# A change to a kernel

A Trainium2 kernel in raw Bass. Each change is traced through the code before it is run; then its result is given, and at the end why.

## The inputs

From the reference program:

~~~python
D_MODEL = 1024
BATCH = 1
SEQ = 1024
DEPTH = 2
A_HEADS = 8
A_HEAD_DIM = 64
A_WIDTH = A_HEADS * A_HEAD_DIM
IDX_HEADS = 8
IDX_DIM = 64
TOPK_MAX = 256
Q_BLOCK = 128
REL_BUCKETS = 32
REL_MAX_DIST = 128
B_HEADS = 4
B_KEY_DIM = 64
B_VAL_DIM = 128
B_KEY_WIDTH = B_HEADS * B_KEY_DIM
B_VAL_WIDTH = B_HEADS * B_VAL_DIM
GATE_RANK = 16
GATE_NORMALIZER = 16.0
GLA_CHUNK = 64
LRU_WIDTH = D_MODEL
LRU_BLOCKS = 4
LRU_BLOCK_DIM = LRU_WIDTH // LRU_BLOCKS
CONV_WIDTH = 4
LRU_C = 8.0
EPS = 1e-6
N_EVEN = (DEPTH + 1) // 2
N_ODD = DEPTH // 2
EVEN_SPLIT_SIZES = (
    A_WIDTH, A_WIDTH, A_WIDTH, A_WIDTH,
    IDX_HEADS * IDX_DIM, IDX_DIM, IDX_HEADS,
    B_KEY_WIDTH, B_KEY_WIDTH, B_VAL_WIDTH,
    B_VAL_WIDTH, GATE_RANK,
)
EVEN_IN = sum(EVEN_SPLIT_SIZES)
MIX_WIDTH_EVEN = A_WIDTH + B_VAL_WIDTH
kernel_name = "hybrid_dsa_gla_rglru_sandwich"
_drawn_inputs = setup_inputs
def setup_inputs(seed: int = 0) -> dict:
    key = jax.random.key(seed)
    ks = jax.random.split(key, 20)
    f32 = jnp.float32
    def nrm(k, shape, scale):
        return jax.random.normal(k, shape, f32) * scale
    u = jax.random.uniform(ks[16], (N_ODD, LRU_WIDTH), f32, 0.9, 0.999)
    a0 = u ** (1.0 / LRU_C)
    return {
        'x': nrm(ks[0], (BATCH, SEQ, D_MODEL), 1.0),
        'rel_bias': nrm(ks[1], (REL_BUCKETS, A_HEADS), 0.2),
        'pre_norm': 1.0 + nrm(ks[2], (DEPTH, D_MODEL), 0.05),
        'post_norm': 1.0 + nrm(ks[3], (DEPTH, D_MODEL), 0.05),
        'even_w_in': nrm(ks[4], (N_EVEN, D_MODEL, EVEN_IN), D_MODEL ** -0.5),
        'even_gate_w2': nrm(ks[5], (N_EVEN, GATE_RANK, B_KEY_WIDTH), GATE_RANK ** -0.5),
        'even_gate_b2': nrm(ks[6], (N_EVEN, B_KEY_WIDTH), 0.1),
        'even_w_out': nrm(ks[7], (N_EVEN, MIX_WIDTH_EVEN, D_MODEL), MIX_WIDTH_EVEN ** -0.5),
        'odd_w_in': nrm(ks[8], (N_ODD, D_MODEL, 2 * LRU_WIDTH), D_MODEL ** -0.5),
        'odd_conv_w': nrm(ks[9], (N_ODD, CONV_WIDTH, LRU_WIDTH), CONV_WIDTH ** -0.5),
        'odd_conv_b': nrm(ks[10], (N_ODD, LRU_WIDTH), 0.02),
        'odd_w_a': nrm(ks[11], (N_ODD, LRU_BLOCKS, LRU_BLOCK_DIM, LRU_BLOCK_DIM), LRU_BLOCK_DIM ** -0.5),
        'odd_b_a': nrm(ks[12], (N_ODD, LRU_WIDTH), 0.02),
        'odd_w_x': nrm(ks[13], (N_ODD, LRU_BLOCKS, LRU_BLOCK_DIM, LRU_BLOCK_DIM), LRU_BLOCK_DIM ** -0.5),
        'odd_b_x': nrm(ks[14], (N_ODD, LRU_WIDTH), 0.02),
        'odd_lambda': jnp.log(a0) - jnp.log1p(-a0),
        'odd_w_out': nrm(ks[15], (N_ODD, LRU_WIDTH, D_MODEL), LRU_WIDTH ** -0.5),
    }
def setup_inputs(seed=0):
    import zlib
    import numpy as np
    out = dict(_drawn_inputs(seed))
    spreads = {}
    factors = {'rel_bias': 3.087, 'odd_b_a': 22.387, 'odd_b_x': 8.0}
    for name, (base, spread) in spreads.items():
        noise = np.random.default_rng([zlib.crc32(name.encode()), seed]).standard_normal(out[name].shape)
        drawn = base * np.exp(spread * noise) if base else spread * noise
        out[name] = __import__('jax').numpy.asarray(drawn.astype(out[name].dtype))
    for name, factor in factors.items():
        out[name] = (out[name] * factor).astype(out[name].dtype)
    return out
~~~

## The kernel

This version passes the check below. Parts that the changes do not touch are left out, as marked.

~~~python
# ... lines 1 to 4 stand in the diff
from concourse import mybir
F32 = mybir.dt.float32
F32R = mybir.dt.float32r
BF16 = mybir.dt.bfloat16
I32 = mybir.dt.int32
ALU = mybir.AluOpType
ACT = mybir.ActivationFunctionType
P = 128
T = 1024
D = 1024
NT = T // P
KD = D // P
HALF = 512
A_HEADS, A_DIM = 8, 64
PAIRS = A_HEADS // 2
TOPK = 256
B_HEADS, B_KEY, B_VAL = 4, 64, 128
CHUNK = 64
NCH = T // CHUNK
RANK = 16
BUCKETS, MAX_DIST = 32, 128
NEAR = 2 * P
LRU_BLOCKS = 4
EPS = 1e-6
LRU_C = 8.0
NEG = -3.0e38
AQ, AK, AV, AG = 0, 512, 1024, 1536
# ... lines 32 to 40 stand in the diff
class Tally:
    def __init__(self, sem):
        self.sem, self.n = sem, 0
# ... lines 44 to 48 left out
def rounds(eng, count, *per_round):
    bases = [t.n for t, _ in per_round]
    with eng.Fori(0, count) as i:
# ... lines 52 to 56 left out
def build(nc, x, rel_bias, pre_norm, post_norm, even_w_in, even_gate_w2, gate_b2, even_w_out,
          odd_w_in, odd_channels, odd_w_a, odd_w_x, odd_w_out, near_buckets, out):
    ctx = ExitStack()
    KB = 1024
    BASE = 16512
    R0, R1, R2, R3 = BASE, BASE + 64 * KB, BASE + 128 * KB, BASE + 168 * KB
    R4 = R3 + 39424
    def at(name, shape, dt, offset):
        return nc.alloc_sbuf_tensor_at(name, shape, dt, offset=offset)
    def dram(name, shape):
        return nc.dram_tensor(name, shape, F32).ap()
    def sem(name):
        return ctx.enter_context(nc.semaphore(name))
# ... lines 70 to 99 left out
    for qb in QBS:
# ... lines 101 to 104 left out
    nearm = at("nearm", [P, NT, NEAR], BF16, R3 + (o1 + 3 * P) * 4)
    v = at("v", [P, NT, A_HEADS * A_DIM], F32, R3 + (o1 + 3 * P) * 4 + 4 * KB)
    def score_of(qb):
        return score[:, sc_off[qb]:sc_off[qb] + (qb + 1) * P]
    def mask_of(qb):
        return score_of(qb) if qb in QBS else low_mask[:, qb * P:(2 * qb + 1) * P]
# ... lines 111 to 115 left out
    SM = R1 + 62 * KB + 256
    cand = at("cand", [P, 6], I32, SM)
# ... lines 118 to 126 stand in the diff
    g_n0 = at("g_n0", [P, T], F32, R1 + 44 * KB)
    g_n1 = at("g_n1", [P, T], F32, R1 + 40 * KB)
    g_c = at("g_c", [P, T], F32, R2 + 20 * KB)
    kn = at("kn", [P, 2, 2, P], F32, R1 + 44 * KB)
    g_d = at("g_d", [P, T], F32, R1 + 32 * KB)
    gjunk = at("gjunk", [P, B_HEADS, B_VAL], BF16, R2 + 19 * KB)
    reset = at("reset", [P, T], BF16, R2 + 16 * KB)
    tri = at("tri", [P, P], I32, R2 + 18 * KB)
    tri_f = at("tri_f", [P, P], F32, R2 + 18 * KB + 512)
    att = at("att", [P, 2, B_HEADS, P], F32, R2 + 32 * KB)
    state = at("state", [P, 4, 2, B_VAL], F32, R2 + 36 * KB)
    g_st = at("g_st", [P, 2, B_HEADS * B_VAL], F32, R1 + 32 * KB)
    qkH = [at("qkH0", [P, 2, T], F32R, R1 + 16 * KB), at("qkH1", [P, 2, T], F32R, R2 + 16 * KB)]
# ... lines 140 to 202 left out
    C_AV, C_BV, C_BQK, C_AG, C_BG, C_PAIR, C_WOE, C_ODD, C_WOO = 4, 8, 12, 16, 20, 24, 32, 40, 56
# ... lines 204 to 222 left out
    def last_product(c):
        if c < C_AV:
            return nth_product("first", FIRST.index((c, 1)))
        if c < C_BQK:
            i, n = divmod(c - C_AV, 4)
            return nth_product(("av", "bv")[i], n // 2, NT - 1)
        if c < C_AG:
            return nth_product("bqk", BQK_ORDER[c - C_BQK], 1)
# ... lines 231 to 233 left out
    def before_in_slot(c):
        return c - 4 if c < C_BQK else (c - 4 if c < C_BQK + 2 else c - 2)
# ... lines 236 to 243 stand in the diff
        if n % 3 == 2:
            INDEXED.append(("av", 0, n // 3))
# ... lines 246 to 251 left out
    rms_ready, h_ready, h_turned, hh_done, hl_done = (sem(n) for n in ("rms_ready", "h_ready", "h_turned", "hh_done", "hl_done"))
    proj_full, proj_high, proj_free = sem("proj_full"), sem("proj_high"), sem("proj_free")
# ... lines 254 to 259 stand in the diff
    gla_const, ln_ready, cum_ready, exp_ready, decs_ready = (sem(n) for n in ("gla_const", "ln_ready", "cum_ready", "exp_ready", "decs_ready"))
    kn_full, kn_ready, att_full, att_ready, u_full, st_ready, o_full, o_out, gla_norm, gla_scaled = (
        sem(n) for n in ("kn_full", "kn_ready", "att_full", "att_ready", "u_full", "st_ready", "o_full", "o_out", "gla_norm", "gla_scaled"))
# ... lines 263 to 285 left out
        sem(n) for n in ("gate_full", "gate_sig", "decay_done", "tanh_done", "ratio_done", "mult_done", "y_done"))
    x2_in, o2_out = [sem("x2_in0"), sem("x2_in1")], [sem("o2_out0"), sem("o2_out1")]
    ys_hi, ys_lo, mix2_full, post2_rms, post2_done, x2_ready = (sem(n) for n in ("ys_hi", "ys_lo", "mix2_full", "post2_rms", "post2_done", "x2_ready"))
    dve_step, act_step, pool_step, pe_step = sem("dve_step"), sem("act_step"), sem("pool_step"), sem("pe_step")
# ... lines 290 to 292 left out
    ODD_BANK = [0, 1, 6, 7]
# ... lines 294 to 299 left out
    ATT_BANK, O_BANK = 2, 4
    S_BANK = [2, 4]
    IX_BANK = [2, 4, 6]
    TURN_BANK = [1, 6]
# ... lines 304 to 312 left out
        qb = n % NT
# ... lines 314 to 326 left out
    for a, count in enumerate([4, 4, 2, 2, 2, 2, 4, 4] + [2] * 16):
# ... lines 328 to 335 left out
    def _(sp):
# ... lines 337 to 399 left out
        def load_a_gate(p, hf):
            if p == 1:
                sp.wait_ge(mask_ready, len(QBS))
            else:
                sp.wait_ge(out_done, (p - 1) * NT + 4 * (hf + 1))
            cols = slice(hf * HALF, (hf + 1) * HALF)
            sp.dma_start(a_gate[:, cols], gate_d[p, :, cols]).then_inc(a_gate_in[hf], 16)
# ... lines 407 to 412 left out
        for hf in range(2):
# ... lines 414 to 419 left out
        for hf in range(2):
# ... lines 421 to 492 left out
    def _(pool):
        def low(c):
            pool.wait_ge(w_hi, c + 1)
            if C_WOE <= c < C_ODD:
                k = c - C_WOE
                pool.tensor_tensor(woL[:, k, :], raw_row[:, c % 2, :], woH[:, k, :].bitcast(F32), ALU.subtract).then_inc(w_lo, 1)
            elif c >= C_WOO:
                k = c - C_WOO
                pool.tensor_tensor(w2oL[k][:, :], raw_row[:, c % 2, :], w2oH[k][:, :].bitcast(F32), ALU.subtract).then_inc(w_lo, 1)
            elif c >= C_ODD:
                s = (c - C_ODD) % 3
                pool.tensor_tensor(w_slot_L[s][:, :, :], raw[:, c % 2, :, :], w_slot_H[s][:, :, :].bitcast(F32), ALU.subtract).then_inc(w_lo, 1)
# ... lines 505 to 510 stand in the diff
        pool.wait_ge(pool_step, 1)
        pool.affine_select(out=ident[:, :], in_=ident[:, :], compare_op=ALU.not_equal, fill=1.0, base=0,
# ... lines 513 to 515 left out
        for c in range(4):
            low(c)
        pool.wait_ge(mixed_hi, 1)
        pool.tensor_tensor(mxL[:, :, :], rawm[:, :, :], mxH[:, :, :].bitcast(F32), ALU.subtract).then_inc(mixed_lo, 1)
        low(4)
        low(5)
        for n, qb in enumerate(QBS):
            pool.wait_ge(acc_done, A_HEADS * (n + 1))
            diag = score_of(qb)[:, qb * P:(qb + 1) * P]
            pool.affine_select(out=diag, in_=diag, compare_op=ALU.is_ge, fill=NEG, base=0,
                               pattern=[[-1, P]], channel_multiplier=1).then_inc(diag_done, 1)
            if n in (1, 2):
                low(C_AV + 1 + n)
            if n == 0:
                pool.memset(low_mask[:, :], 0.0).then_inc(pool_step, 1)
                pool.wait_ge(pool_step, 2)
                for b in range(2):
                    pool.affine_select(out=mask_of(b), in_=mask_of(b), compare_op=ALU.is_ge, fill=NEG, base=b * P,
                                       pattern=[[-1, (b + 1) * P]], channel_multiplier=1).then_inc(mask_low, 1)
# ... lines 535 to 542 stand in the diff
        pool.wait_ge(pool_step, 4)
        pool.memset(reset[:, 0:T:CHUNK], 0.0).then_inc(gla_const, 1)
        pool.affine_select(out=tri_f[:, :], in_=tri_f[:, :], compare_op=ALU.is_gt, fill=1.0, base=0,
                           pattern=[[-1, P]], channel_multiplier=1).then_inc(pool_step, 1)
        pool.wait_ge(pool_step, 5)
        pool.memset(tri_f[0:64, 64:P], 0.0).then_inc(pool_step, 1)
        pool.wait_ge(pool_step, 6)
# ... lines 550 to 562 stand in the diff
            gn = g_back[t // 4][:, t % 4, :].rearrange("p (h n) -> p h n", h=B_HEADS)
            rs = grstd[:, t * B_HEADS:(t + 1) * B_HEADS].unsqueeze(2).to_broadcast([P, B_HEADS, B_VAL])
            pool.tensor_tensor(gn, gn, rs, ALU.mult).then_inc(gla_scaled, 1)
        def near_bias(n, e):
            p, qb = divmod(n, NT)
# ... lines 568 to 571 left out
            elif p:
                pool.wait_ge(s_masked[1], n - NT + 1)
            dst = mask_of(qb)[:, (qb + 1) * P - w:]
            pool.tensor_tensor(dst, nearm[:, qb, NEAR - w:NEAR], near[:, p % 2 * 2 + e, NEAR - w:NEAR], ALU.add).then_inc(near_ready, 1)
        def near_first(n):
            if n in QBS:
                pool.wait_ge(mask_ready, QBS.index(n) + 1)
# ... lines 579 to 597 left out
        for t in range(1, NT):
# ... lines 599 to 604 left out
            pool.tensor_tensor(msL[:, t % 2, :, :], mixT[:, :, t * P:(t + 1) * P], msH[:, t % 2, :, :].bitcast(F32),
                               ALU.subtract).then_inc(ms_lo, 1)
        def low_gates(n):
            pool.wait_ge(gw_hi, n + 1)
            pool.tensor_tensor(gwL[:, :, :, :], gw_raw[:, :, :, :], gwH[:, :, :, :].bitcast(F32), ALU.subtract).then_inc(gw_lo, 1)
# ... lines 610 to 618 left out
    def _(act):
        def high(c):
# ... lines 621 to 632 left out
            if c >= C_ODD:
# ... lines 634 to 636 left out
                if i >= 3:
                    act.wait_ge(odd_full, ODD_HALVES.index((i - 3, 1)) + 1)
# ... lines 639 to 643 left out
        steps = Tally(act_step)
        def own(ins):
            steps(ins)
            act.wait_ge(act_step, steps.n)
        def square(t, tile, ss, junk):
            own(act.activation(junk[:, :], tile, ACT.Square, accum_out=ss[:, t:t + 1]))
        def root(t, ss, done):
            act.activation(rms[:, t:t + 1], ss[:, t:t + 1], ACT.Sqrt, bias=epst, scale=1.0 / D).then_inc(done, 1)
# ... lines 652 to 668 left out
        def high_first(q):
            c, hf = FIRST[q]
            cols = slice(hf * HALF, (hf + 1) * HALF)
            act.wait_ge(proj_full, q + 1)
            if c < C_AV:
                act.wait_ge(h_ready, c + 1)
                act.activation(iqH[:, c, cols], ps[:, q % 2, :], ACT.Copy).then_inc(proj_high, 1)
            else:
                act.activation(iwblr[0:A_HEADS, cols], ps[64:64 + A_HEADS, q % 2, :], ACT.Copy)
                act.activation(iwblr[IW_BLR_AT:IW_BLR_AT + RANK, cols], ps[IW_BLR_AT:IW_BLR_AT + RANK, q % 2, :], ACT.Copy)
                act.activation(ikH[0:64, cols], ps[0:64, q % 2, :], ACT.Copy).then_inc(proj_high, 1)
# ... lines 680 to 703 left out
        for q in range(3, 2 * N_IQ):
            high_first(q)
            if q == 3:
# ... lines 707 to 709 left out
                act.dma_start(bias_d, brow[:, :].unsqueeze(1).to_broadcast([A_HEADS, P, 3 * P])).then_inc(bias_out, 16)
# ... lines 711 to 714 left out
        def relus(qb, c):
            banks, w = pieces((qb + 1) * P)
            for e in range(2):
                n = QBS.index(qb) * A_HEADS + 2 * c + e
# ... lines 719 to 724 left out
        def values_out(name, s, t):
            q = nth_product(name, s, t)
# ... lines 727 to 732 stand in the diff
                relus(a, b)
            else:
                values_out(name, a, b)
            if i in (7, 11):
                high(C_AV + 2 + (i == 11))
        for c in (8, 9):
# ... lines 739 to 748 stand in the diff
            for hf in range(2):
                act.wait_ge(proj_full, nth_product("gate", pr, hf) + 1)
                act.activation(g_l[:, hf * HALF:(hf + 1) * HALF], ps[:, GATE_BANK(pr, hf), :], ACT.Identity,
                               bias=b2[:, pr:pr + 1]).then_inc(proj_copied, 1)
        act.wait_ge(proj_copied, copy_count("gate", 1, 1))
        for t in range(NT):
# ... lines 755 to 759 left out
            if t == 2:
                own(act.activation(g_n0[:, :], g_n0[:, :], ACT.Exp, scale=-1.0))
            if t == 3:
                own(act.activation(g_n1[:, :], g_n1[:, :], ACT.Exp, scale=-1.0))
            if t == 4:
# ... lines 765 to 770 stand in the diff
            act.wait_ge(cum_ready, 2 * pr + 1)
            act.activation(g_a[:, :], g_c[:, :], ACT.Exp, scale=1.0 / 16).then_inc(exp_ready, 1)
            act.activation(g_b[:, :], g_c[:, :], ACT.Exp, scale=-1.0 / 16).then_inc(exp_ready, 1)
            act.wait_ge(cum_ready, 2 * pr + 2)
            act.activation(g_d[:, :], g_d[:, :], ACT.Exp, scale=-1.0 / 16).then_inc(exp_ready, 1)
        for n, i in enumerate(BQK_ORDER):
            for hf in range(2):
# ... lines 778 to 783 stand in the diff
        def keys_out(t):
            act.wait_ge(kn_full, t + 1)
# ... lines 786 to 788 left out
        def gla_result(u):
# ... lines 790 to 796 left out
            for h in range(B_HEADS):
                ins = act.activation(gjunk[:, h, :], ps[:, O_BANK + h % 2, h // 2 * B_VAL:(h // 2 + 1) * B_VAL], ACT.Square,
                                     accum_out=gssq[:, u * B_HEADS + h:u * B_HEADS + h + 1])
            ins.then_inc(o_out, 1)
        for i in range(16):
# ... lines 802 to 804 left out
            if c > C_AG:
                act.wait_ge(gate_out[hf], 16 * (c - C_AG))
# ... lines 807 to 815 left out
                if i == gla_at(t)[0]:
                    keys_out(t)
# ... lines 818 to 828 stand in the diff
            act.activation(qkH[p % 2][:, j, hf * HALF:(hf + 1) * HALF], ps[:, PAIR_BANK(p, f), :], ACT.Copy,
                           scale=LOGIT_SCALE[j]).then_inc(proj_high, 1)
        def exponent(n, e):
            i, c, w = buffer_of(n, e), column_of(n, e), (n % NT + 1) * P
            act.wait_ge(max_ready[e], n + 1)
            act.activation(prob[:, i, 0:w], prob[:, i, 0:w], ACT.Exp, bias=nmx[:, c:c + 1],
                           accum_out=lsum[:, c:c + 1]).then_inc(exp_done[e], 1)
# ... lines 836 to 846 left out
        for a in range(NW + 2):
# ... lines 848 to 861 left out
            if a == 30:
# ... lines 863 to 865 left out
                act.activation(lam_e, lam_e, ACT.Exp, scale=-1.0).then_inc(lam_1, 1)
# ... lines 867 to 920 left out
        def sigmoids(n):
            for j in range(2):
                if n:
                    act.wait_ge(recurred, 2 * (n - 1) + j + 1)
                for g, dst, bias in ((0, t_r, bias_a), (1, t_i, bias_x)):
                    act.wait_ge(gate_full, 4 * n + 2 * j + g + 1)
                    b = S_BANK[g]
                    act.activation(dst[:, j, :].rearrange("p (b w) -> p b w", b=2), ps[:, b:b + 2, :], ACT.Sigmoid,
                                   bias=bias[:, 2 * n + j:2 * n + j + 1]).then_inc(gate_sig, 1)
# ... lines 930 to 1000 left out
    def _(dve):
        steps = Tally(dve_step)
        def own(ins):
            steps(ins)
            dve.wait_ge(dve_step, steps.n)
# ... lines 1006 to 1012 left out
        def low_h(t):
# ... lines 1014 to 1016 left out
            dve.tensor_tensor(hL[:, :, toks], ps[:, b:b + 2, :].rearrange("p b (k n) -> p (b k) n", n=P),
                              hH[:, :, toks].bitcast(F32), ALU.subtract).then_inc(hl_done, 1)
        def low_first(q):
            c, hf = FIRST[q]
            cols = slice(hf * HALF, (hf + 1) * HALF)
            dve.wait_ge(proj_high, q + 1)
            if c < C_AV:
                dve.wait_ge(h_ready, c + 5)
                dve.tensor_tensor(iqL[:, c, cols], ps[:, q % 2, :], iqH[:, c, cols].bitcast(F32), ALU.subtract).then_inc(proj_free, 1)
            else:
                dve.tensor_tensor(ikL[0:64, cols], ps[0:64, q % 2, :], ikH[0:64, cols].bitcast(F32), ALU.subtract).then_inc(proj_free, 1)
# ... lines 1028 to 1043 left out
        for qb in QBS:
            w = (qb + 1) * P
            for h in range(A_HEADS):
                dve.wait_ge(relu_done, n + 1)
                if h == 0:
                    dve.tensor_scalar(score_of(qb), relu[:, n % 2, 0:w], wq[:, qb, h:h + 1], None, ALU.mult).then_inc(acc_done, 1)
                else:
                    dve.wait_ge(acc_done, n)
                    dve.scalar_tensor_tensor(score_of(qb), relu[:, n % 2, 0:w], wq[:, qb, h:h + 1], score_of(qb),
                                             ALU.mult, ALU.add).then_inc(acc_done, 1)
                n += 1
        dve.wait_ge(diag_done, len(QBS))
# ... lines 1056 to 1065 stand in the diff
                own(dve.scalar_tensor_tensor(cand[:, cols], cand[:, cols], 1 << (BITS - 2 - i), rej[:, cols],
                                             ALU.bitwise_xor, ALU.bitwise_xor))
            else:
                own(dve.tensor_tensor(cand[:, cols], cand[:, cols], rej[:, cols], ALU.bitwise_xor))
        def gates_summed(pr):
            dve.wait_ge(ln_ready, pr + 1)
            g_l, g_n = ((g_a, g_n0), (kdec[:, 1, :], g_n1))[pr]
            own(dve.scalar_tensor_tensor(g_l[:, :], g_l[:, :], 0.0, g_n[:, :], ALU.min, ALU.subtract))
            dve.tensor_tensor_scan(g_c[:, :], reset[:, :], g_l[:, :], 0.0, ALU.mult, ALU.add).then_inc(cum_ready, 1)
            dve.wait_ge(cum_ready, 2 * pr + 1)
            gc = g_c[:, :].rearrange("p (c n) -> p c n", n=CHUNK)
            last = gc[:, :, CHUNK - 1:CHUNK].to_broadcast([P, NCH, CHUNK])
            dve.tensor_tensor(g_d[:, :].rearrange("p (c n) -> p c n", n=CHUNK), gc, last, ALU.subtract).then_inc(cum_ready, 1)
        def keys_decayed(pr):
            dve.wait_ge(exp_ready, 3 * pr + 1)
            dve.wait_ge(proj_copied, copy_count("bqk", 2 + pr, 1))
            dve.tensor_copy(decay[:, pr, :], g_a[:, CHUNK - 1:T:CHUNK])
            dve.scalar_tensor_tensor(bqk[:, pr, :], bqk[:, pr, :], B_KEY ** -0.5, g_a[:, :], ALU.mult, ALU.mult)
            dve.wait_ge(exp_ready, 3 * pr + 2)
            dve.tensor_tensor(kdec[:, pr, :], bqk[:, 2 + pr, :], g_b[:, :], ALU.mult)
            dve.wait_ge(exp_ready, 3 * pr + 3)
            dve.tensor_tensor(bqk[:, 2 + pr, :], bqk[:, 2 + pr, :], g_d[:, :], ALU.mult).then_inc(decs_ready, 1)
        def gla_mask(t):
            dve.wait_ge(gla_const, 4)
            dve.wait_ge(att_full, 2 * (t + 1))
            if t >= 2:
                dve.wait_ge(o_full, t - 1)
            dve.copy_predicated(att[:, t % 2, :, :].rearrange("p (j e) n -> p e j n", j=2),
                                tri[:, :].unsqueeze(1).unsqueeze(1).to_broadcast([P, 2, 2, P]),
                                ps[:, ATT_BANK:ATT_BANK + 2, 0:NEAR].rearrange("p e (j n) -> p e j n", j=2)).then_inc(att_ready, 1)
        def gla_state(t):
            for c in (2 * t, 2 * t + 1):
                if c == NCH - 1:
                    break
                dve.wait_ge(u_full, 4 * (t + 1))
                if c:
                    dve.wait_ge(st_ready, c)
                if c >= 3:
                    dve.wait_ge(o_full, (c - 3) // 2 + 1)
                for pr in range(2):
                    ins = dve.scalar_tensor_tensor(state[:, (c + 1) % 4, pr, :], state[:, c % 4, pr, :], decay[:, pr, c:c + 1],
# ... lines 1107 to 1150 stand in the diff
            own(dve.tensor_scalar(eqt[:, 0:w], score_of(qb), th, None, ALU.is_equal))
            own(dve.tensor_tensor_scan(rank[:, 0:w], onet.to_broadcast([P, w]), eqt[:, 0:w], 0.0, ALU.mult, ALU.add))
            own(dve.scalar_tensor_tensor(rank[:, 0:w], rank[:, 0:w], need[:, j:j + 1], eqt[:, 0:w], ALU.is_le, ALU.mult))
            own(dve.scalar_tensor_tensor(rank[:, 0:w], score_of(qb), th, rank[:, 0:w], ALU.is_gt, ALU.add))
            dve.tensor_scalar(mask_of(qb), rank[:, 0:w], -1.0, -NEG, ALU.add, ALU.mult).then_inc(mask_ready, 1)
            dve.wait_ge(mask_ready, QBS.index(qb) + 1)
        def odd_decay():
            dve.wait_ge(lam_1, 1)
            own(dve.tensor_scalar(lam_p, lam_e, 2.0, None, ALU.add))
# ... lines 1160 to 1171 left out
        def low_pair_result(p, f):
            hf, j = divmod(f, 2)
            cols = slice(hf * HALF, (hf + 1) * HALF)
            dve.wait_ge(proj_high, 2 * N_IQ + 4 * p + f + 1)
            dve.scalar_tensor_tensor(qkL[p % 2][:, j, cols], ps[:, PAIR_BANK(p, f), :], LOGIT_SCALE[j], qkH[p % 2][:, j, cols].bitcast(F32),
                                     ALU.mult, ALU.subtract).then_inc(proj_free, 1)
        def masked(n, e):
# ... lines 1179 to 1186 left out
            dve.tensor_tensor_reduce(out=prob[:, i, 0:w].rearrange("p (b w) -> p b w", b=banks),
                                     in0=ps[:, b:b + banks, 0:wb],
                                     in1=mask_of(qb).rearrange("p (b w) -> p b w", b=banks),
                                     scale=1.0, scalar=NEG, op0=ALU.add, op1=ALU.max,
                                     accum_out=mx[:, c:c + 1]).then_inc(s_masked[e], 1)
            dve.wait_ge(s_masked[e], n + 1)
            dve.tensor_scalar(nmx[:, c:c + 1], mx[:, c:c + 1], -1.0, None, ALU.mult).then_inc(max_ready[e], 1)
        def inverses(n):
# ... lines 1195 to 1198 left out
            dve.tensor_copy(rl[:, n % 2, :, :], inv.unsqueeze(2).to_broadcast([P, 2, A_DIM])).then_inc(rl_ready, 1)
# ... lines 1200 to 1214 left out
        def gate_b(i):
            j, hf = B_PIECES[i]
            cols = slice(hf * HALF, (hf + 1) * HALF)
# ... lines 1218 to 1223 stand in the diff
            if a == 0:
                for hf in range(2):
# ... lines 1226 to 1242 left out
            if a == 0:
                dve.wait_ge(gla_root, 1)
# ... lines 1245 to 1252 stand in the diff
        def after(t, b, weight, full_rms, xt, tmp, x_in_sems, posts, xs, wait_out=None):
            dve.wait_ge(full_rms, t + 1)
# ... lines 1255 to 1262 left out
            dve.tensor_tensor(dst[:, t % 2, :], xt[:, t % 2, :], tmp[:, t % 2, :], ALU.add).then_inc(xs, 1)
# ... lines 1264 to 1297 left out
        def low_conv(n, j):
            dve.wait_ge(xch_done, 2 * n + j + 1)
            dve.tensor_tensor(xcL[:, j, :], xc[:, j, :], xcH[:, j, :].bitcast(F32), ALU.subtract).then_inc(xcl_done, 1)
# ... lines 1301 to 1303 left out
        def ratio(n, j):
            dve.wait_ge(tanh_done, 2 * n + j + 1)
            own(dve.tensor_tensor(t_r[:, j, :], t_a[:, j, :], t_a[:, j, :], ALU.mult))
            dve.scalar_tensor_tensor(y[:, 2 * n + j, :], t_r[:, j, :], 1.0, y[:, 2 * n + j, :], ALU.add, ALU.mult).then_inc(ratio_done, 1)
        def silu_half(n, j, hf):
            i = odd_half(n, 2 + j, hf)
            cols = slice(hf * HALF, (hf + 1) * HALF)
            dve.wait_ge(sgg_done, evictions(i)[1])
            dve.tensor_tensor(silu_g[:, j, cols], ps[:, ODD_BANK[i % 4], :], silu_g[:, j, cols], ALU.mult).then_inc(silu_g_done, 1)
        def recur(n, j):
# ... lines 1314 to 1316 left out
            dve.tensor_tensor_scan(y[:, 2 * n + j, :], t_a[:, j, :], t_i[:, j, :], 0.0, ALU.mult, ALU.add).then_inc(recurred, 1)
# ... lines 1318 to 1321 left out
        def low_y(k):
            dve.wait_ge(ys_hi, k + 1)
            dve.tensor_tensor(ysL[k][:, :], y[:, k, :], ysH[k][:, :].bitcast(F32), ALU.subtract).then_inc(ys_lo, 1)
# ... lines 1325 to 1352 left out
        for hf in range(2):
# ... lines 1354 to 1356 left out
        for hf in range(2):
# ... lines 1358 to 1370 left out
    def _(pe):
        steps = Tally(pe_step)
        def own(ins):
            steps(ins)
            pe.wait_ge(pe_step, steps.n)
# ... lines 1376 to 1380 left out
        def weights_first(bank, weights, hf, xs=(lambda k: hH[:, k, :], lambda k: hL[:, k, :]), ks=range(KD)):
            cols = slice(hf * HALF, (hf + 1) * HALF)
            for k in ks:
                last = three(ps[:, bank, :], [w[:, k, :] for w in weights], [h(k)[:, cols] for h in xs], k, KD)
# ... lines 1385 to 1398 left out
        def token_tile(name, i, t, ks=range(KD)):
# ... lines 1400 to 1405 left out
            for k in ks:
                last = three(ps[:, q % 2, 0:NEAR], (hH[:, k, toks], hL[:, k, toks]),
# ... lines 1408 to 1413 left out
        def turn_h(t, src, first_bank, full):
            for k in range(KD):
                last = pe.transpose(ps[:, first_bank + k // 4, k % 4 * P:(k % 4 + 1) * P], src[:, t % 2, k * P:(k + 1) * P], ident[:, :])
# ... lines 1417 to 1440 left out
        for t in range(NT):
            last = pe.matmul(ps[:, nth_product("iw") % 2, t * A_HEADS:(t + 1) * A_HEADS], iwblr[0:A_HEADS, t * P:(t + 1) * P],
# ... lines 1443 to 1446 left out
        def head_product(e, b, w, q, k):
# ... lines 1448 to 1450 left out
            for i in range(banks):
                cols = slice(i * wb, (i + 1) * wb)
# ... lines 1453 to 1455 left out
        def side_by_side(products):
            last = [None, None]
# ... lines 1458 to 1490 left out
        def gla_turn(t):
# ... lines 1492 to 1501 left out
            for pr in range(2):
                last = pe.transpose(ps[:, O_BANK, NEAR + pr * P:NEAR + (pr + 1) * P], bqk[:, 2 + pr, toks], ident[:, :])
# ... lines 1504 to 1522 left out
        def gla_output(u):
# ... lines 1524 to 1528 left out
            for pr in range(2):
                cols = slice(pr * B_VAL, (pr + 1) * B_VAL)
# ... lines 1531 to 1536 left out
                for e in range(2):
                    h = 2 * pr + e
                    last = pe.matmul(ps[:, O_BANK + e, cols], att[:, u % 2, h, :], bv[:, u, h * B_VAL:(h + 1) * B_VAL],
# ... lines 1540 to 1548 left out
        def pair_part(p, f, part):
# ... lines 1550 to 1558 left out
            last = weights_first(PAIR_BANK(p, f), (wH[:, j], wL[:, j]), hf, ks=range(2 * part, 2 * part + 2))
# ... lines 1560 to 1573 left out
        def turn(g):
            n, first, m = BLOCKS[g]
            for e in range(2):
# ... lines 1577 to 1580 left out
                for i in range(m):
                    last = pe.transpose(ps[:, TURN_BANK[e], i * P:(i + 1) * P],
# ... lines 1583 to 1599 left out
        def turn_gla(i):
# ... lines 1601 to 1606 left out
            for t in range(NT // 2):
                last = pe.transpose(ps[:, 0, t * P:(t + 1) * P], g_back[hf][:, t, j * P:(j + 1) * P], ident[:, :])
# ... lines 1609 to 1633 left out
        def out_tile(t, s, mh, ml, woh, wol, lo_done, freed, full):
# ... lines 1635 to 1640 left out
            for hf in range(2):
                cols = slice(hf * HALF, (hf + 1) * HALF)
                for k in range(KD):
                    last = three(ps[:, S_BANK[s] + hf, :], (mh[:, s, k, :], ml[:, s, k, :]), (woh[:, k, cols], wol[:, k, cols]), k, KD)
            last.then_inc(full, 1)
        def turn_h1(t, s):
# ... lines 1647 to 1649 left out
            for k in range(KD):
                last = pe.transpose(ps[:, 6 + k // 4, k % 4 * P:(k % 4 + 1) * P], hn1[:, s, k * P:(k + 1) * P], ident[:, :])
# ... lines 1652 to 1660 left out
        def odd_chunk(i, ks=range(KD)):
# ... lines 1662 to 1670 left out
            last = weights_first(ODD_BANK[i % 4], (w_slot_H[c % 3], w_slot_L[c % 3]), hf,
# ... lines 1672 to 1766 left out
~~~

## The check

Each version is built for the chip and then run in the instruction-level simulator with its race detector on. The run must end, and the outputs must be finite and agree with the reference within bounds. A version can fail by a data race, a semaphore race, a deadlock, NaN or inf, wrong values, a read of memory that it has not written, or a refusal by the build. The simulator fills memory that was never written with NaN and refuses most reads of bytes that still belong to an earlier tile.

## Change 1, to the kernel above

~~~diff
--- before.py
+++ after.py
@@ -1,4 +1,5 @@
 from contextlib import ExitStack, contextmanager
+import itertools
 from itertools import zip_longest
 import numpy as np
 import concourse.bass as bass
@@ -32,9 +33,12 @@
 IQ, IK, BQ, BV, BG, BLR = 2048, 2560, 2632, 3144, 3656, 4168
 IW_BLR_AT = 96
 QBS = list(range(TOPK // P, NT))
-GROUPS = ([2, 5, 7], [3, 4, 6])
-COL = {qb: n for n, qb in enumerate(GROUPS[0] + GROUPS[1])}
+GROUPS = ([6, 3], [5, 4, 2])
+SIGNED = [7]
+COL = {qb: n for n, qb in enumerate(GROUPS[0] + GROUPS[1] + SIGNED)}
+BY_COUNT = len(QBS) - len(SIGNED)
 BITS = 31
+ULP_STEP = 1.25 * 2.0 ** -24
 LOGIT_SCALE = (A_DIM ** -0.5, 1.0)
 def pieces(w):
     return (1, w) if w <= HALF else (2, w // 2)
@@ -118,9 +122,12 @@
     rej = at("rej", [P, 6], I32, SM + 32)
     cnt = at("cnt", [P, 6], F32, SM + 64)
     need = at("need", [P, 6], F32, SM + 96)
-    eqt = at("eqt", [P, T], BF16, R1 + 60 * KB)
+    eqt = at("eqt", [P, T], BF16, R2 + 20 * KB)
     rank = at("rank", [P, T], F32, R1 + 56 * KB)
-    junk1 = at("junk1", [P, 3, T], BF16, R1 + 56 * KB)
+    junk1 = at("junk1", [P, 2, T], BF16, R1 + 56 * KB)
+    signs = at("signs", [P, T], BF16, R1 + 60 * KB)
+    fix = at("fix", [P, 6], F32, SM + 128)
+    fix_i = at("fix_i", [P, 2], I32, SM + 152)
     kdec = at("kdec", [P, 2, T], F32, R1 + 48 * KB)
     g_a = at("g_a", [P, T], F32, R1 + 36 * KB)
     g_b = at("g_b", [P, T], F32, R1 + 44 * KB)
@@ -236,8 +243,12 @@
     def gla_at(t):
         turned = 7 * t // 4 + 1
         return turned, turned + 1, min(turned + 3, 15)
-    MASK_BESIDE = (29, 31, 34, 38, 42, 44, 48, 52)
-    STATE_BESIDE = (31, 32, 36, 40, 44, 46, 50, 54)
+    SUMMED_BESIDE, DECAYED_BESIDE = (23, 28), (28, 32)
+    MASK_BESIDE = (35, 38, 42, 47, 52, 55, 59)
+    STATE_BESIDE = (38, 40, 44, 49, 55, 57)
+    SIGNS_VALUE = [t % 2 for t in range(3 * NT)]
+    SIGNS_KEYS = [1, 1, 1, 0, 1, 1, 1, 0]
+    SIGNS_GATES = [1] * 14 + [0, 0]
     INDEXED = []
     for n in range(len(QBS) * PAIRS):
         INDEXED.append(("score", QBS[n // PAIRS], n % PAIRS))
@@ -254,6 +265,9 @@
     bias_sum, bias_row, bias_out = sem("bias_sum"), sem("bias_row"), sem("bias_out")
     ik_twice = sem("ik_twice")
     sc_full, relu_done, acc_done, diag_done = (sem(n) for n in ("sc_full", "relu_done", "acc_done", "diag_done"))
+    cand_zero = sem("cand_zero")
+    signs_summed, signs_judged, bit_settled = ([sem(f"{n}{b}") for b in range(len(SIGNED))]
+                                               for n in ("signs_summed", "signs_judged", "bit_settled"))
     mask_ready, mask_low, near_base = sem("mask_ready"), sem("mask_low"), sem("near_base")
     gate_out = [sem("gate_out0"), sem("gate_out1")]
     w2_in = sem("w2_in")
@@ -505,6 +519,22 @@
             else:
                 s = dst_slot(c)
                 pool.tensor_tensor(wL[:, s, :, :], raw[:, c % 2, :, :], wH[:, s, :, :].bitcast(F32), ALU.subtract).then_inc(w_lo, 1)
+        settles = itertools.count()
+        def settle_signs():
+            j, b = divmod(next(settles), len(SIGNED))
+            w, col = (SIGNED[b] + 1) * P, slice(BY_COUNT + b, BY_COUNT + b + 1)
+            pool.wait_ge(signs_summed[b], j + 1)
+            pool.tensor_scalar(rej[:, col], cnt[:, col], float(w - 2 * TOPK + 1), float(1 << (BITS - j)) if j else -1.0,
+                               ALU.is_gt, ALU.mult).then_inc(signs_judged[b], 1)
+            pool.wait_ge(signs_judged[b], j + 1)
+            if j == 0:
+                last = pool.tensor_scalar(cand[:, col], rej[:, col], 1 << (BITS - 1), None, ALU.bitwise_xor)
+            elif j < BITS:
+                last = pool.scalar_tensor_tensor(cand[:, col], cand[:, col], 1 << (BITS - 1 - j), rej[:, col], ALU.bitwise_xor, ALU.bitwise_xor)
+            else:
+                last = pool.tensor_tensor(cand[:, col], cand[:, col], rej[:, col], ALU.bitwise_xor)
+            last.then_inc(bit_settled[b], 1)
+        pool.memset(cand[:, BY_COUNT:].bitcast(F32), 0.0).then_inc(cand_zero, 1)
         pool.memset(ident[:, :], 0.0).then_inc(pool_step, 1)
         pool.memset(epst, EPS).then_inc(const_done, 1)
         pool.memset(onet, 1.0).then_inc(const_done, 1)
@@ -535,8 +565,12 @@
         pool.wait_ge(mask_low, 2)
         pool.tensor_copy(nearm[:, 0, P:NEAR], mask_of(0)).then_inc(near_base, 1)
         pool.tensor_copy(nearm[:, 1, :], mask_of(1)).then_inc(near_base, 1)
-        for c in range(8, C_BQK + 2):
-            low(c)
+        for i in range(3):
+            for c in (8 + 2 * i, 9 + 2 * i):
+                low(c)
+            for t in range(NT):
+                for n in range(SIGNS_VALUE[i * NT + t]):
+                    settle_signs()
         pool.wait_ge(proj_full, nth_product("bqk", BQK_ORDER[0], 0))
         pool.memset(tri_f[:, :], 0.0).then_inc(pool_step, 1)
         pool.memset(reset[:, :], 1.0).then_inc(pool_step, 1)
@@ -550,13 +584,19 @@
         pool.tensor_copy(tri[:, :], tri_f[:, :]).then_inc(gla_const, 1)
         pool.memset(att[:, :, :, :], 0.0).then_inc(gla_const, 1)
         pool.memset(state[:, 0, :, :], 0.0).then_inc(gla_const, 1)
-        for c in range(C_BQK + 2, C_AG + 2):
-            low(c)
+        for n in range(4):
+            for hf in range(2):
+                for m in range(SIGNS_KEYS[2 * n + hf]):
+                    settle_signs()
+            low(C_BQK + 2 + n)
         for i in range(KD):
             for hf in range(2):
                 pool.wait_ge(proj_copied, copy_count("g", C_AG + i, hf))
                 pool.tensor_tensor(gst[:, hf, :], gst[:, hf, :], g_sig[:, :], ALU.mult).then_inc(silu_done, 1)
-            low(C_AG + 2 + i)
+                if hf:
+                    low(C_AG + 2 + i)
+                for m in range(SIGNS_GATES[2 * i + hf]):
+                    settle_signs()
         def scale_gla(t):
             pool.wait_ge(gla_norm, 1)
             pool.wait_ge(g_back_in[t // 4], 16)
@@ -727,6 +767,21 @@
             act.wait_ge(proj_full, q + 1)
             dst = v if name == "av" else bv
             act.activation(dst[:, t, s * NEAR:(s + 1) * NEAR], ps[:, q % 2, 0:NEAR], ACT.Copy).then_inc(proj_copied, 1)
+        sums = itertools.count()
+        def sum_signs():
+            s = next(sums)
+            j, b = divmod(s, len(SIGNED))
+            qb, col = SIGNED[b], slice(BY_COUNT + b, BY_COUNT + b + 1)
+            if s == 0:
+                act.wait_ge(cand_zero, 1)
+            else:
+                act.wait_ge(signs_summed[(s - 1) % len(SIGNED)], (s - 1) // len(SIGNED) + 1)
+            if j == 0:
+                act.wait_ge(diag_done, QBS.index(qb) + 1)
+            else:
+                act.wait_ge(bit_settled[b], j)
+            act.activation(signs[:, 0:(qb + 1) * P], score_of(qb), ACT.Sign, bias=cand[:, col].bitcast(F32), scale=-1.0,
+                           accum_out=cnt[:, col]).then_inc(signs_summed[b], 1)
         act.wait_ge(bias_out, 16)
         for i, (name, a, b) in enumerate(INDEXED):
             if name == "score":
@@ -739,10 +794,14 @@
             high(c)
         for t in range(NT):
             values_out("av", 1, t)
+            for n in range(SIGNS_VALUE[t]):
+                sum_signs()
         for c in (10, 11):
             high(c)
         for t in range(NT):
             values_out("bv", 0, t)
+            for n in range(SIGNS_VALUE[NT + t]):
+                sum_signs()
         for c in (12, 13):
             high(c)
         for pr, g_l in ((0, g_a), (1, kdec[:, 1, :])):
@@ -765,6 +824,8 @@
                 act.activation(g_n0[:, :], g_n0[:, :], ACT.Ln, bias=onet).then_inc(ln_ready, 1)
             if t == 5:
                 act.activation(g_n1[:, :], g_n1[:, :], ACT.Ln, bias=onet).then_inc(ln_ready, 1)
+            for n in range(SIGNS_VALUE[2 * NT + t]):
+                sum_signs()
         def exponents(pr):
             if pr:
                 act.wait_ge(decs_ready, 1)
@@ -778,6 +839,8 @@
                 q = nth_product("bqk", i, hf)
                 act.wait_ge(proj_full, q + 1)
                 act.activation(bqk[:, i, hf * HALF:(hf + 1) * HALF], ps[:, q % 2, :], ACT.Copy).then_inc(proj_copied, 1)
+                for m in range(SIGNS_KEYS[2 * n + hf]):
+                    sum_signs()
             high(C_BQK + 2 + n)
             if n % 2 == 0:
                 exponents(n // 2)
@@ -818,11 +881,15 @@
             for t in range(NT):
                 if i == gla_at(t)[2]:
                     gla_result(t)
+            for m in range(SIGNS_GATES[i]):
+                sum_signs()
         act.wait_ge(o_out, NT)
         act.activation(grms, gssq, ACT.Sqrt, bias=epst, scale=1.0 / B_VAL).then_inc(gla_root, 1)
         def split_pair(p, f):
             hf, j = divmod(f, 2)
             act.wait_ge(proj_full, nth_product("pair", p, f) + 1)
+            if p == 1:
+                act.wait_ge(mask_ready, len(QBS))
             if p >= 2:
                 for e in range(2):
                     act.wait_ge(s_full[e], NT * (p - 1))
@@ -1056,10 +1123,12 @@
         cand_f = cand[:, :].bitcast(F32)
         def count(qb, threshold, op, dst):
             j = COL[qb]
-            return steps(dve.tensor_scalar(junk1[:, j % 3, 0:(qb + 1) * P], score_of(qb), threshold, None, op, ALU.add,
+            if j >= 2:
+                dve.wait_ge(dve_step, steps.n - 1)
+            return steps(dve.tensor_scalar(junk1[:, j % 2, 0:(qb + 1) * P], score_of(qb), threshold, None, op, ALU.add,
                                            accum_out=dst[:, j:j + 1]))
         def settle(i):
-            cols = slice(0, 6)
+            cols = slice(0, BY_COUNT)
             dve.wait_ge(dve_step, steps.n)
             own(dve.tensor_scalar(rej[:, cols], cnt[:, cols], float(TOPK), float(1 << (BITS - 1 - i)), ALU.is_lt, ALU.mult))
             if i < BITS - 1:
@@ -1107,44 +1176,49 @@
                                                    ps[:, 6 + c % 2, pr * B_VAL:(pr + 1) * B_VAL], ALU.mult, ALU.add)
                 ins.then_inc(st_ready, 1)
         def beside(n):
-            if n == 20:
+            if n in DECAYED_BESIDE:
+                keys_decayed(DECAYED_BESIDE.index(n))
+            if n in SUMMED_BESIDE:
                 dve.wait_ge(gla_const, 1)
-                gates_summed(0)
-            if n == 25:
-                keys_decayed(0)
-                gates_summed(1)
-            if n == 28:
-                keys_decayed(1)
+                gates_summed(SUMMED_BESIDE.index(n))
             if n in MASK_BESIDE:
                 gla_mask(MASK_BESIDE.index(n))
             if n in STATE_BESIDE:
                 gla_state(STATE_BESIDE.index(n))
-        for g in range(2):
-            for qb in GROUPS[g]:
-                count(qb, 0.0, ALU.is_ge, cnt)
-            dve.wait_ge(dve_step, steps.n)
-        own(dve.tensor_scalar(rej[:, :], cnt[:, :], float(TOPK), -1.0, ALU.is_lt, ALU.mult))
-        own(dve.tensor_scalar(cand[:, :], rej[:, :], 1 << 30, None, ALU.bitwise_xor))
-        for g in range(2):
-            for qb in GROUPS[g]:
-                count(qb, cand_f[:, COL[qb]:COL[qb] + 1], ALU.is_ge, cnt)
-            dve.wait_ge(dve_step, steps.n)
+        counted = slice(0, BY_COUNT)
+        for qb in GROUPS[0] + GROUPS[1]:
+            count(qb, 0.0, ALU.is_ge, cnt)
+        dve.wait_ge(dve_step, steps.n)
+        own(dve.tensor_scalar(rej[:, counted], cnt[:, counted], float(TOPK), -1.0, ALU.is_lt, ALU.mult))
+        own(dve.tensor_scalar(cand[:, counted], rej[:, counted], 1 << (BITS - 1), None, ALU.bitwise_xor))
+        for qb in GROUPS[0] + GROUPS[1]:
+            count(qb, cand_f[:, COL[qb]:COL[qb] + 1], ALU.is_ge, cnt)
         for i in range(BITS - 1):
             settle(i)
             for g in range(2):
                 for qb in GROUPS[g]:
-                    if g:
-                        dve.wait_ge(dve_step, steps.n - 2)
                     count(qb, cand_f[:, COL[qb]:COL[qb] + 1], ALU.is_ge, cnt)
                 beside(2 * i + g)
-        for n in range(2 * (BITS - 1), 2 * BITS):
-            beside(n)
         settle(BITS - 1)
-        for g in range(2):
-            for qb in GROUPS[g]:
-                count(qb, cand_f[:, COL[qb]:COL[qb] + 1], ALU.is_gt, cnt)
+        for qb in GROUPS[0] + GROUPS[1]:
+            count(qb, cand_f[:, COL[qb]:COL[qb] + 1], ALU.is_gt, cnt)
+        dve.wait_ge(dve_step, steps.n)
+        own(dve.tensor_scalar(need[:, counted], cnt[:, counted], -1.0, float(TOPK), ALU.mult, ALU.add))
+        def settle_ties(b):
+            qb, col = SIGNED[b], slice(BY_COUNT + b, BY_COUNT + b + 1)
+            th, above, over, over_above = cand_f[:, col], fix[:, 0:1], cnt[:, col], fix[:, 1:2]
+            w = (qb + 1) * P
+            dve.wait_ge(bit_settled[b], BITS + 1)
+            own(dve.tensor_scalar(above, th, -ULP_STEP, None, ALU.mult))
+            own(dve.scalar_tensor_tensor(above, th, ULP_STEP, above, ALU.mult, ALU.max))
+            own(dve.tensor_tensor(above, th, above, ALU.add))
+            steps(dve.tensor_scalar(junk1[:, 0, 0:w], score_of(qb), th, None, ALU.is_gt, ALU.add, accum_out=over))
+            steps(dve.tensor_scalar(junk1[:, 1, 0:w], score_of(qb), above, None, ALU.is_gt, ALU.add, accum_out=over_above))
             dve.wait_ge(dve_step, steps.n)
-        own(dve.tensor_scalar(need[:, :], cnt[:, :], -1.0, float(TOPK), ALU.mult, ALU.add))
+            own(dve.tensor_scalar(fix_i[:, 0:1], over, float(TOPK), None, ALU.is_ge))
+            own(dve.copy_predicated(th, fix_i[:, 0:1], above))
+            own(dve.copy_predicated(over, fix_i[:, 0:1], over_above))
+            own(dve.tensor_scalar(need[:, col], over, -1.0, float(TOPK), ALU.mult, ALU.add))
         def make_mask(qb):
             w, j = (qb + 1) * P, COL[qb]
             th = cand_f[:, j:j + 1]
@@ -1218,6 +1292,13 @@
             dve.wait_ge(b_gate_in[j], 16)
             dve.wait_ge(b_turned, i + 1)
             dve.tensor_tensor(mixT[:, KD // 2 + j, cols], ps[:, 0, :], mixT[:, KD // 2 + j, cols], ALU.mult).then_inc(b_gated, 1)
+        gla_state(6)
+        make_mask(2)
+        make_mask(3)
+        make_mask(4)
+        gla_mask(7)
+        settle_ties(0)
+        gla_state(7)
         for f in range(2):
             low_pair_result(0, f)
         for a in range(NW + 3):
@@ -1245,8 +1326,8 @@
                 dve.reciprocal(grstd, grms).then_inc(gla_norm, 1)
             if a == NT + 4:
                 gate_first_pair()
-            if a + 2 < NT:
-                make_mask(a + 2)
+            if a + 5 < NT:
+                make_mask(a + 5)
         dve.wait_ge(ms_hi, 1)
         dve.tensor_tensor(msL[:, 0, :, :], mixT[:, :, 0:P], msH[:, 0, :, :].bitcast(F32), ALU.subtract).then_inc(ms_first, 1)
         dve.wait_ge(row_in, 32)
~~~

### Trace

1. Hunks in order.
   - Imports `itertools`.
   - `GROUPS`, `SIGNED` and `COL` change: columns 6→0, 3→1, 5→2, 4→3, 2→4, 7→5, with `BY_COUNT`=5.
   - `eqt` moves to R2+20K. `junk1` has two slots at R1+56..60K, `signs` is at R1+60..62K, and `fix`/`fix_i` are at SM+128..160.
   - New `*_BESIDE` and `SIGNS_*` schedules.
   - New semaphores `cand_zero`, `signs_summed`, `signs_judged`, `bit_settled`.
   - Pool gains `settle_signs` and a memset of `cand` column 5, with its `low` calls interleaved.
   - ACT gains `sum_signs`, and `split_pair` gains a `mask_ready` wait.
   - DVE counts only five blocks. It adds `settle_ties`, runs masks 2..4 and the GLA tail before the attention loop, and uses `make_mask(a + 5)`.

2. Are there enough rounds? `SIGNS_VALUE` sums to 12, `SIGNS_KEYS` to 6 and `SIGNS_GATES` to 14, giving 32. `divmod(s, 1)` gives j=0..31, and `settle_ties` waits `bit_settled[0]` ≥ BITS+1 = 32. The counts match.

3. Bits. The j=0 round yields rej ∈ {0,-1}, then XOR 1<<30. Round j=1 rejects 1<<30 and tries 1<<29. Round j=30 rejects 2 and tries 1. Round j=31 rejects 1 only. DVE's `settle(i)` with i=j-1 uses the same values.

4. Comparison for w=1024. The accumulator holds less − greater. Reject when it exceeds 1024−512+1=513. With no equal score, less=768 gives 512 (keep) and 769 gives 514 (reject). With one equal score, 768 gives 513 (keep) and 769 gives 515 (reject). Two equal scores with less=768 give 514, a false rejection, so the search ends one float below. There the count above `th` is ≥256, and `settle_ties` adds |th|·1.25·2^-24. That is 0.625 ulp at mantissa 1 and nearly 1.25 ulp at mantissa 2, so both round to one ulp. `copy_predicated` then replaces `th` and `over`. A threshold at the smallest negative subnormal would not move, but the 256th of at least 897 live scores landing exactly on zero is rare.

5. Can `th` be infinite or NaN? A positive search tries 2.0 and then 2^65 at most when 2.0 is kept. A negative one tries about -3.7e19. Adding the 3e38 of masked entries stays finite.

6. Handshake on column 5. ACT round 0 waits `cand_zero` 1 and `diag_done` 6. Later rounds wait `signs_summed` (s) and `bit_settled` (j). Pool waits `signs_summed` j+1, writes `rej`, waits `signs_judged` j+1, then writes `cand`. The next `cnt` and `signs` writes follow the completions of the previous readers and writers. Each semaphore has one incrementing engine with one increment in flight, so no other increment can meet its waits.

7. Do DVE and Pool share bytes? DVE uses columns 0:5 via `counted` and `cols`, while Pool and ACT use byte range 20..24 of each row. DVE touches column 5 only after `bit_settled` 32, which also follows Pool's last `cnt` read. They are disjoint or ordered.

8. `junk1` with two slots. Counts run in columns 0,1 | 2,3,4. Before column 2, `steps.n` is base+2 and the wait is base+1, so column 0 is complete. Column 3 waits for column 1 and column 4 for column 2. `own` calls inside `beside` only raise the value. The next round's `settle` waits for everything. The slot reuse is ordered.

9. `eqt` at R2+20..22K overlaps `g_c` (20..24K) and `qkH1` (16..24K). ACT's reads of `g_c` precede `exp_ready` 5, covered by `keys_decayed(1)` at beside 32, before any mask. For `qkH1`, ACT now has `act.wait_ge(mask_ready, len(QBS))` for p=1, and mask 7 is the sixth. This also covers `tri`, read by `gla_mask(7)` earlier on DVE. `gjunk` is 19..20K and does not touch `eqt`.

10. Could that new wait deadlock? DVE raises `mask_ready` to 6 at the end of a=2. A deadlock needs DVE to want pair 1's split, or an exponent queued behind it on ACT, by a ≤ 2. The placement of pair 1's split in both loops is left out. `load_a_gate(1)` already waits for the same value. No printed line shows the cycle.

11. GLA order on DVE. The last beside index is 59. Masks 0..6 fall at 35,38,42,47,52,55,59, and states 0..5 at 38,40,44,49,55,57. For t = 1 to 6, `gla_state(t)` needs o_full t, so output t−1 needs mask t−1 and state t−1. State 1 at 40 follows mask 0 at 35 and state 0 at 38. State 4 at 55 needs output 3, with mask 3 at 47 and state 3 at 49. Mask 6 at 59 needs output 4, with mask 4 at 52 and state 4 at 55. The tail is state 6, masks 2..4, mask 7, ties, state 7, so removing the beside 60..61 loop loses nothing.

12. Does the tie wait close a circle? `gla_at(t)[2]` is 4,5,7,9,11,12,14,15. ACT's 32nd sum is at i=13, after `gla_result(5)` at 12 and before `gla_result(6)` at 14. Result 5 needs mask 5 (55) and state 5 (57). `keys_out(7)` at 13 needs PE's turn. Output 7, which needs `gla_state(7)`, is consumed only at i=15. The sum does not depend on anything DVE issues after `settle_ties`.

13. Pool and ACT interleave. In the value stage Pool does `low(8)`, `low(9)`, four settles, `low(10)` and so on. ACT does `high(8)`, `high(9)`, four sums, `high(10)`. In the key stage both do the sums and settles and then chunk 14+n. At gate index k Pool waits ACT's copy k, then any `low(C_AG+2+i)`, then settles. ACT's next sum is at k+1. Whether that chunk's `high` precedes is in left-out lines; the natural position at an odd index satisfies it.

14. `gates_summed(0)` at 23 waits `gla_const` 1, after Pool's twelfth settle. ACT reaches that sum without waiting for DVE's GLA work. At 28 `keys_decayed(0)` goes first, so `g_c` is rewritten only after `exp_ready` 3.

15. Rank and masks. `rank` covers R1+56..60K and not `signs`, so masks 2..4 may run while ACT still sums block 7. Mask 7 overwrites `score_of(7)` only after `bit_settled` 32. `settle_ties` reuses `junk1` after `mask_ready` 3, so `rank` is dead by then.

16. Operands. ACT takes a `[P,1]` fp32 bias and an accumulator output, both supported. Pool's operands are all SBUF. Its int32 `bitwise_xor` and `scalar_tensor_tensor` are new on that engine; the Trainium skill does not say whether they are accepted. Who else uses SM bytes before Pool's opening memset is in left-out lines.

17. Weighing. No printed line yields a race, a circle or a wrong count. The riskiest new access is `eqt` inside `qkH1`, closed by the `mask_ready` wait in `split_pair`. Residual risk lies in Pool's integer operations, the early memset of `cand` and the unseen position of pair 1's split. A pass is forecast.

Verdict before the run: it passes the check (chance of passing: 73 in 100).

### Result

The version was refused by the build.

~~~text
AssertionError: SBUF tensor fix_i_96 offset=145944 not aligned to 32
  line 1845, in kernel: build(nc, **args)
  line 130, in build: fix_i = at("fix_i", [P, 2], I32, SM + 152)
  line 69, in at: return nc.alloc_sbuf_tensor_at(name, shape, dt, offset=offset)
~~~

## Trying a fix

The message says that `fix_i`, at offset 145944, does not start at a multiple of 32. `R1` is 16512 + 65536 = 82048, and `SM` is `R1 + 62 * KB + 256` = 145792, which is 4556 * 32. The change's line `fix_i = at("fix_i", [P, 2], I32, SM + 152)` places it directly after the 24 bytes of `fix`; 152 is 4 * 32 + 24, so the start is 24 past a boundary. The other printed offsets from `SM` (0, 32, 64, 96, 128) and the changed `eqt`, `junk1` and `signs` are aligned. A repair has to give the predicate an integer word without an allocation off the boundary. `SM + 160` would be aligned, but it takes bytes whose users may stand in left-out lines. `settle_ties` uses only columns 0 and 1 of `fix`, so an I32 view of columns 4 and 5 supplies the word inside bytes already claimed.

~~~diff
--- before.py
+++ after.py
@@ -128,5 +128,5 @@
     signs = at("signs", [P, T], BF16, R1 + 60 * KB)
     fix = at("fix", [P, 6], F32, SM + 128)
-    fix_i = at("fix_i", [P, 2], I32, SM + 152)
+    fix_i = fix[:, 4:6].bitcast(I32)
     kdec = at("kdec", [P, 2, T], F32, R1 + 48 * KB)
     g_a = at("g_a", [P, T], F32, R1 + 36 * KB)
~~~

The view makes no allocation of its own, so the alignment assertion has nothing left to refuse. Only DVE touches its word, at 16 bytes into each row of `fix`, apart from `above` and `over_above`, and `own` orders its write before both predicated copies. The view is sliced as `cand_f` is. Risk remains in faults that the build had not reached: Pool's integer operations, early users of `cand`'s bytes, and the left-out placement of pair 1's split. A pass is more likely than not. Chance of passing: 72 in 100.

The patched version was refused by the build.

~~~text
AssertionError: tensor_scalar on nc.gpsimd: op0=bitwise_xor and op1=bypass must each be one of bypass, add, subtract, mult, max, min, is_equal, is_gt, is_ge, is_le, is_lt, the Pool engine's TENSOR_SCALAR op set (neuron-cc: NCC_IXCG966 "Instruction engine check failed (Pool)"; a bit-vector op pair is a Vector-engine-only form there, NCC_IBIR766). not_equal and the bit-vector ops run on nc.vector.tensor_scalar; divide, pow, mod and abs_max on neither engine's tensor_scalar
  line 1845, in kernel: build(nc, **args)
  line 506, in build: @block.gpsimd
  line 573, in _: settle_signs()
  line 531, in settle_signs: last = pool.tensor_scalar(cand[:, col], rej[:, col], 1 << (BITS - 1), None, ALU.bitwise_xor)
~~~

### A second try, on top of the first

The first fault is gone: the build passes `fix_i` and refuses what it hid. The message says that Pool's `tensor_scalar` has no bit-vector op; the change's `settle_signs` calls it with `bitwise_xor`, and its `scalar_tensor_tensor` and `tensor_tensor` rounds hold the same slip. Each round flips one trial bit and restores the previous one on a rejection. With b = 1 << (BITS - 1 - j), a positive candidate moves by b, or by b - 2b = -b when rejected; a negative one moves oppositely. Round 0 gives 2^30 or -2^30 - 1. Additions can therefore replace the flips, but `cand` holds up to 31 significant bits, beyond fp32. The Trainium skill's GPSIMD Engine Reference makes an all-int32 `tensor_tensor` add exact. Column 5 of `need`, unused until `settle_ties`, can hold the sign. Moving the rounds to DVE would tie its order to ACT's.

~~~diff
--- before.py
+++ after.py
@@ -521,18 +521,19 @@
                 pool.tensor_tensor(wL[:, s, :, :], raw[:, c % 2, :, :], wH[:, s, :, :].bitcast(F32), ALU.subtract).then_inc(w_lo, 1)
         settles = itertools.count()
+        judged = [Tally(s) for s in signs_judged]
         def settle_signs():
             j, b = divmod(next(settles), len(SIGNED))
             w, col = (SIGNED[b] + 1) * P, slice(BY_COUNT + b, BY_COUNT + b + 1)
             pool.wait_ge(signs_summed[b], j + 1)
-            pool.tensor_scalar(rej[:, col], cnt[:, col], float(w - 2 * TOPK + 1), float(1 << (BITS - j)) if j else -1.0,
-                               ALU.is_gt, ALU.mult).then_inc(signs_judged[b], 1)
-            pool.wait_ge(signs_judged[b], j + 1)
+            judged[b](pool.tensor_scalar(rej[:, col], cnt[:, col], float(w - 2 * TOPK + 1), -float(1 << (BITS - j)) if j else -1.0,
+                                         ALU.is_gt, ALU.mult))
+            pool.wait_ge(signs_judged[b], judged[b].n)
             if j == 0:
-                last = pool.tensor_scalar(cand[:, col], rej[:, col], 1 << (BITS - 1), None, ALU.bitwise_xor)
-            elif j < BITS:
-                last = pool.scalar_tensor_tensor(cand[:, col], cand[:, col], 1 << (BITS - 1 - j), rej[:, col], ALU.bitwise_xor, ALU.bitwise_xor)
+                judged[b](pool.tensor_scalar(need[:, col], rej[:, col], 2.0, 1.0, ALU.mult, ALU.add))
+                judged[b](pool.tensor_scalar(cand[:, col], rej[:, col], float(1 << BITS), float(1 << (BITS - 1)), ALU.mult, ALU.add))
             else:
-                last = pool.tensor_tensor(cand[:, col], cand[:, col], rej[:, col], ALU.bitwise_xor)
-            last.then_inc(bit_settled[b], 1)
+                judged[b](pool.tensor_scalar(rej[:, col], rej[:, col], float((1 << (BITS - j)) >> 1), need[:, col], ALU.add, ALU.mult))
+            pool.wait_ge(signs_judged[b], judged[b].n)
+            pool.tensor_tensor(cand[:, col], cand[:, col], rej[:, col], ALU.add).then_inc(bit_settled[b], 1)
         pool.memset(cand[:, BY_COUNT:].bitcast(F32), 0.0).then_inc(cand_zero, 1)
         pool.memset(ident[:, :], 0.0).then_inc(pool_step, 1)
~~~

Every op left on Pool's column 5 is in the printed set. The fp32 steps handle only zero, one and signed powers of two, so they are exact, and the integer add gives the same candidates as the flips. `signs_judged` has one incrementing engine and each wait counts all its increments so far. Risks are the mix of an immediate and a pointer scalar, the simulator's integer add, earlier users of column 5 of `need`, and unseen waits that the build had not reached. A pass is somewhat likelier than not. Chance of passing: 62 in 100.

The patched version passed the check.

The run confirms that this version builds and passes in the simulator; it was not run on a chip. Both refusals are cured with no part of the change given up. Some phrases are too wide. The second message lists the ops of Pool's `tensor_scalar` alone, so it does not show that the `scalar_tensor_tensor` and `tensor_tensor` rounds "hold the same slip", nor that "every op left" is in its set: the `tensor_tensor` add rests on the Trainium skill and on the passing run. "Each round flips one trial bit": the last only restores. "The fp32 steps handle only zero, one and signed powers of two": the comparison also reads counts such as 514, which fp32 holds exactly.

## Why change 1 failed

Two build rules decide the case. The first, from the first message, is that a tensor placed with `alloc_sbuf_tensor_at` as this kernel calls it, with only a name, shape, dtype and offset, must start at a multiple of 32 bytes. The small tensors already there, `cand`, `rej`, `cnt` and `need`, keep it: each takes 24 bytes in a partition, but they stand 32 apart.

The second, from the message after the first try, is that Pool's `tensor_scalar` takes only the listed arithmetic and comparison ops; the bit-vector ops run on `nc.vector.tensor_scalar`. Before the change these lines were safe because DVE alone settled all six columns. The change gave column 5 to Pool and carried DVE's `ALU.bitwise_xor` along with it.

The first assertion comes in the allocation section, before any engine program is built, so it hid the second.

On a chip. The build refuses this version, so no program exists and nothing reaches a chip.

The trace in hindsight. Step 1 noted "`fix`/`fix_i` are at SM+128..160", and no later step tested either start address. Placement was thus assumed legal once the ranges did not overlap. The printed code gave all the numbers for the start, and a strong hint of the rule: four neighbours, `cand`, `rej`, `cnt` and `need`, each need 24 bytes but stand 32 apart, and `fix_i` alone breaks the spacing.

Step 16 noticed that the integer `bitwise_xor` was new on Pool and left it open; step 17 listed it as residual risk and still forecast a pass. The second message shows that this doubt was right for `tensor_scalar`; the build never reached the `scalar_tensor_tensor` form. Step 17 was wrong to call the access of `eqt` inside `qkH1` the riskiest. The early memset and the position of pair 1's split were not what the build reported, and neither stopped the patched version.

The build refused the failing version before anything ran, so its own result neither confirms nor refutes the trace's schedule and semaphore steps. The patched version keeps that schedule and passed. A recount of steps 2, 4, 8 and 12 finds their numbers right.

To carry over. When a change adds tensors at hand-computed SBUF offsets, reduce each start address modulo 32 as well as checking for overlap, above all where a small tensor is packed directly behind one whose size is not a multiple of 32 bytes. When a change moves arithmetic to another engine, check each op against what that engine accepts: `bitwise_xor` in DVE's `tensor_scalar` does not carry over to Pool's, while sums that stay exact can replace it.
